# A change to a kernel

A Trainium2 kernel in Tile. Each change is traced through the code before it is run; then its result is given, and at the end why.

## The inputs

From the reference program:

~~~python
D_MODEL = 1024
BATCH = 1
SEQ = 512
DEPTH = 2
N_MIXERS = 2
N_LAYERS_A = (DEPTH + 1) // 2
N_LAYERS_B = DEPTH // 2
A_HEADS = 4
A_QK_DIM = D_MODEL // (2 * A_HEADS)
A_V_DIM = D_MODEL // A_HEADS
A_CHUNK = 128
A_HQ = A_HEADS * A_QK_DIM
A_HV = A_HEADS * A_V_DIM
A_IN_COLS = 2 * A_HQ + 2 * A_HV + 2 * A_HEADS
B_HEADS = 8
B_HEAD_DIM = D_MODEL // (2 * B_HEADS)
B_V_DIM = 2 * B_HEAD_DIM
B_ROT_DIM = B_HEAD_DIM // 4
ROPE_THETA = 500000.0
Q_BLOCK = 128
B_IN_COLS = 3 * D_MODEL
N_EXPERTS = 16
N_GROUPS = 4
EXPERTS_PER_GROUP = N_EXPERTS // N_GROUPS
TOP_K = 2
D_EXPERT = 512
MOE_BLOCK = 128
EPS = 1e-6
kernel_name = "hybrid_mlstm_diffattn_grouped_moe"
_drawn_inputs = setup_inputs
def setup_inputs(seed: int = 0) -> dict:
    key = jax.random.key(seed)
    ks = jax.random.split(key, 24)
    f32 = jnp.float32
    nrm = lambda k, shape, s: jax.random.normal(k, shape, f32) * s
    offs = jax.random.randint(ks[2], (BATCH, 1), 0, 4096, dtype=jnp.int32)
    positions = offs + jnp.arange(SEQ, dtype=jnp.int32)[None, :]
    f_bias = jnp.linspace(3.0, 6.0, A_HEADS, dtype=f32)[None, :] + nrm(ks[8], (N_LAYERS_A, A_HEADS), 0.1)
    i_bias = nrm(ks[9], (N_LAYERS_A, A_HEADS), 0.1)
    return {
        "x": nrm(ks[0], (BATCH, SEQ, D_MODEL), 1.0),
        "c": nrm(ks[1], (BATCH, D_MODEL), 1.0),
        "positions": positions,
        "norm1": 1.0 + nrm(ks[3], (DEPTH, D_MODEL), 0.02),
        "norm2": 1.0 + nrm(ks[4], (DEPTH, D_MODEL), 0.02),
        "w_ada": nrm(ks[5], (DEPTH, D_MODEL, 6 * D_MODEL), 0.5 * D_MODEL ** -0.5),
        "b_ada": nrm(ks[6], (DEPTH, 6 * D_MODEL), 0.02),
        "a_w_in": nrm(ks[7], (N_LAYERS_A, D_MODEL, A_IN_COLS), D_MODEL ** -0.5),
        "a_b_if": jnp.concatenate([i_bias, f_bias], axis=-1),
        "a_h_norm": 1.0 + nrm(ks[10], (N_LAYERS_A, A_HV), 0.02),
        "a_w_out": nrm(ks[11], (N_LAYERS_A, A_HV, D_MODEL), A_HV ** -0.5),
        "b_w_in": nrm(ks[12], (N_LAYERS_B, D_MODEL, B_IN_COLS), D_MODEL ** -0.5),
        "b_q_norm": 1.0 + nrm(ks[13], (N_LAYERS_B, B_HEAD_DIM), 0.02),
        "b_k_norm": 1.0 + nrm(ks[14], (N_LAYERS_B, B_HEAD_DIM), 0.02),
        "b_lam_q1": nrm(ks[15], (N_LAYERS_B, B_HEAD_DIM), 0.1),
        "b_lam_k1": nrm(ks[16], (N_LAYERS_B, B_HEAD_DIM), 0.1),
        "b_lam_q2": nrm(ks[17], (N_LAYERS_B, B_HEAD_DIM), 0.1),
        "b_lam_k2": nrm(ks[18], (N_LAYERS_B, B_HEAD_DIM), 0.1),
        "b_o_norm": 1.0 + nrm(ks[19], (N_LAYERS_B, B_V_DIM), 0.02),
        "b_w_out": nrm(ks[20], (N_LAYERS_B, D_MODEL, D_MODEL), D_MODEL ** -0.5),
        "w_router": nrm(ks[21], (D_MODEL, N_EXPERTS), D_MODEL ** -0.5),
        "router_bias": nrm(ks[22], (N_EXPERTS,), 0.01),
        "moe_w_gu": nrm(ks[23], (DEPTH, N_EXPERTS, D_MODEL, 2 * D_EXPERT), D_MODEL ** -0.5),
        "moe_w_down": nrm(jax.random.fold_in(key, 99), (DEPTH, N_EXPERTS, D_EXPERT, D_MODEL), D_EXPERT ** -0.5),
    }
def setup_inputs(seed=0):
    import zlib
    import numpy as np
    out = dict(_drawn_inputs(seed))
    spreads = {}
    factors = {'norm1': 2.78,
     'a_h_norm': 3.254,
     'b_q_norm': 8.0,
     'b_k_norm': 8.0,
     'b_lam_q1': 2.977,
     'b_lam_k1': 3.399,
     'b_lam_q2': 3.238,
     'b_lam_k2': 4.015,
     'b_o_norm': 5.079}
    for name, (base, spread) in spreads.items():
        noise = np.random.default_rng([zlib.crc32(name.encode()), seed]).standard_normal(out[name].shape)
        drawn = base * np.exp(spread * noise) if base else spread * noise
        out[name] = __import__('jax').numpy.asarray(drawn.astype(out[name].dtype))
    for name, factor in factors.items():
        out[name] = (out[name] * factor).astype(out[name].dtype)
    return out
~~~

## The kernel

This version passes the check below. Parts that the changes do not touch are left out, as marked.

~~~python
import math
from contextlib import ExitStack, nullcontext
from itertools import chain, islice
import numpy as np
import concourse.bass as bass
import concourse.tile as tile
from concourse import mybir
from concourse.bass import ds
from concourse._compat import with_exitstack
F32 = mybir.dt.float32
F32R = mybir.dt.float32r
BF16 = mybir.dt.bfloat16
I32 = mybir.dt.int32
AF = mybir.ActivationFunctionType
ALU = mybir.AluOpType
AX = mybir.AxisListType
PSUM = bass.MemoryType.PSUM
DRAM = bass.MemoryType.DRAM
P = 128
S = 512
D = 1024
NT = S // P
NK = D // P
EPS = 1e-6
NEG = -1e30
AH = 4
ADV = 256
AQK = 512
BH = 8
BHD = 64
ROPE_HALF = 8
ROPE_THETA = 500000.0
NE = 16
# ... lines 34 to 39 stand in the diff
N_EARLY = 3, 5
N_LAST = 1, 0
MAGIC = 12582912.0
C1 = 6.28125
C2 = float(np.float32(np.round((2 * math.pi - C1) * 2.0 ** 18) * 2.0 ** -18))
C3 = float(np.float32(2 * math.pi - C1 - C2))
@with_exitstack
def trunk(ctx, tc, x, c, positions, norm1, norm2, w_ada, b_ada, a_w_in, a_b_if, a_h_norm, a_w_out,
          b_w_in, b_q_norm, b_k_norm, b_lam_q1, b_lam_k1, b_lam_q2, b_lam_k2, b_o_norm, b_w_out,
          w_router, router_bias, moe_w_gu, moe_w_down, out, upto=99):
    nc = tc.nc
    V, A, T, G, SP = nc.vector, nc.scalar, nc.tensor, nc.gpsimd, nc.sync
    const = ctx.enter_context(tc.tile_pool(name="const", bufs=1))
    raws = ctx.enter_context(tc.tile_pool(name="raws", bufs=N_RAW))
    wsp = ctx.enter_context(tc.tile_pool(name="wsp", bufs=3))
    small = ctx.enter_context(tc.tile_pool(name="small", bufs=2))
    dram = ctx.enter_context(tc.tile_pool(name="dram", bufs=1, space=DRAM))
# ... lines 57 to 59 left out
    def mm_tile(name):
        return ps_mm.tile([P, 512], F32, tag="mm", name=name)
    def y_tile(name):
        return ps_y.tile([P, 512], F32, tag="y", name=name)
    def t_tile(name):
        return ps_t.tile([P, 512], F32, tag="t", name=name)
    queue = []
    clock = [0, 0]
    def later(delay, fn):
        clock[1] += 1
        queue.append((clock[0] + delay * 1.5, clock[1], fn))
# ... lines 71 to 76 left out
        for _ in range(most):
# ... lines 78 to 90 left out
    start = wsp.tile([P, 4, P], F32, tag="whi", name="start")
    crow, vrow, vrow2, jp = start[0:NK, 0], start[:, 1], start[0:16, 2], start[:, 3]
    SP.dma_start(crow, c.rearrange("o (r p) -> (o r) p", p=P))
    xt = []
# ... lines 95 to 101 left out
    def past(dst):
        G.iota(dst, pattern=[[1, P]], base=0, channel_multiplier=-1, allow_small_or_imprecise_dtypes=True)
    ident = const.tile([P, P], F32, name="ident")
    before = const.tile([P, P], BF16, name="before")
# ... lines 106 to 109 left out
    nhalf = const.tile([P, 16], F32, name="nhalf")
    V.memset(nhalf, -0.5)
    past(jp)
    V.tensor_scalar(ident, jp, 0.0, None, op0=ALU.is_equal)
    V.tensor_scalar(before, jp, 0.0, None, op0=ALU.is_gt)
    pc = t_tile("pc")
    T.transpose(pc[:, 0:NK], crow, ident[0:NK, 0:NK])
    cact = const.tile([P, NK], F32, name="cact")
    A.activation(cact, pc[:, 0:NK], AF.Silu)
    pv = t_tile("pv")
    T.transpose(pv[:, 0:112], vrow[0:112, :], ident[0:112, 0:112])
    T.transpose(pv[:, 112:128], vrow2, ident[0:16, 0:16])
    vcol = const.tile([P, P], F32, name="vcol")
    V.tensor_copy(vcol, pv[:, 0:P])
    badc = vcol[:, 0:96].rearrange("p (l j k) -> p l j k", l=2, j=6)
    n1c = vcol[:, 96:112].rearrange("p (l k) -> p l k", l=2)
    n2c = vcol[:, 112:128].rearrange("p (l k) -> p l k", l=2)
    wrt = const.tile([P, NK, NE], F32, name="wrt")
# ... lines 128 to 135 stand in the diff
    swr = const.tile([P, NE], F32, name="swr")
    slot = const.tile([P, P], F32, name="slot")
    h2ds, yds = [], []
    for l in range(2):
        h2ds.append(dram.tile([S, D], F32, name=f"h2d{l}"))
        yds.append(dram.tile([2 * S, D], F32, name=f"yd{l}"))
    def hold(dst, kt=NK - 1):
        G.tensor_copy(dst, mod[0:dst.shape[0], 0, 0, kt:kt + 1])
    def moe_constants():
        ints = dict(allow_small_or_imprecise_dtypes=True)
        hold(wrt[:, 0, 0:1])
        hold(rbias[:, 0:1])
        SP.dma_start(wrt, w_router.rearrange("(k p) e -> p k e", p=P))
        SP.dma_start(rbias, router_bias.rearrange("(o e) -> o e", o=1).to_broadcast([P, NE]))
# ... lines 150 to 157 stand in the diff
            G.iota(mq[:, :, :, 1], pattern=[[0, 2], [P, 2]], base=2 * P * q - OOB, channel_multiplier=1, **ints)
        G.iota(slot, pattern=[[1, P]], base=0, channel_multiplier=0, **ints)
    loads, last = [], []
    def load(src, a, n, name, where=None, after=None):
        pool, tag, bufs = where or (raws, "raw", N_RAW)
        raw = pool.tile([P, a, n], F32, tag=tag, name=name, bufs=bufs)
        if after is not None:
            G.tensor_copy(raw[:, 0, 0:1], after)
        with tc.issue_after(last[0].ins) if last else nullcontext():
            loads.append(SP.dma_start(raw, src))
        return raw
    def split(raw, a, n, name, on=V):
        hi = wsp.tile([P, a, n], F32R, tag="whi", name=name + "h")
        lo = wsp.tile([P, a, n], F32R, tag="wlo", name=name + "l", bufs=N_LO)
        A.activation(hi, raw, AF.Copy)
        on.tensor_tensor(lo, raw, hi.bitcast(F32), op=ALU.subtract)
        return hi, lo
    def triple(p0, p1, xh, xl, hi, lo, first, last):
        hi, lo = hi.rearrange("p o n -> p (o n)"), lo.rearrange("p o n -> p (o n)")
        order = [(ps, n, i) for i in range(3) for n, ps in enumerate((p0, p1))]
        for ps, n, i in sorted(order, key=lambda o: o[1]) if last else order:
            w = (hi, lo, hi)[i][:, n * 512:(n + 1) * 512]
            T.matmul(ps, (xh, xh, xl)[i], w, start=first and i == 0, stop=last and i == 2)
    wk = lambda w: w.rearrange("(k p) n -> p k n", p=P)
    room = [None, 2, []]
    mod = const.tile([P, 2, 6, NK], F32, name="mod")
    def ada(l, j):
# ... lines 185 to 187 left out
        for ch in range(4):
            raw = load(wk(w_ada[l, ch * 256:(ch + 1) * 256, j * D:(j + 1) * D]), 2, D, f"ada{l}{j}{ch}")
# ... lines 190 to 212 left out
    def ada_half(hf, where):
        accs = []
        for i, j in enumerate((1, 0)):
            acc = room[0].tile([P, D], F32, tag="acc", name=f"acc0{j}{hf}", bufs=2)
            accs.append(acc)
            for ch in range(2):
                raw = load(wk(w_ada[0, ch * 512:(ch + 1) * 512, j * D + hf * 512:j * D + (hf + 1) * 512]), 4, 512,
# ... lines 220 to 225 left out
                for n in range(2):
                    part = acc[:, n * 512:(n + 1) * 512]
                    V.scalar_tensor_tensor(part, raw[:, 2 + n], c[2 + n], part, op0=ALU.mult, op1=ALU.add)
            V.tensor_tensor(acc[:, 0:512], acc[:, 0:512], acc[:, 512:], op=ALU.add)
        def sums():
# ... lines 231 to 241 left out
        V.tensor_tensor(a, a, nrm, op=ALU.mult)
        return a
    def rowbcast(dst, col):
        for hf in range(2):
# ... lines 246 to 254 left out
    def normed_T(l, t, pool, junk, dst, rows, bank):
        ss = small.tile([P, 1], F32, tag="ss", name=f"ss{l}{t}", bufs=4)
        A.activation(junk, xt[t], AF.Square, accum_out=ss)
        r = rstd_of(ss, 1, D, f"r{l}{t}")
        ps = [bank(f"hT{l}{t}{hf}") for hf in range(2)]
        for kt in range(NK):
            T.transpose(ps[kt // 4][:, kt % 4 * P:(kt % 4 + 1) * P], xt[t][:, kt * P:(kt + 1) * P], ident)
        row = rows[t // 2][:, t % 2 * P:(t % 2 + 1) * P]
# ... lines 263 to 265 left out
        for hf in range(2):
# ... lines 267 to 281 left out
        V.tensor_tensor(lo, x, hi.bitcast(F32), op=ALU.subtract)
# ... lines 283 to 289 left out
        for kt in range(NK):
# ... lines 291 to 298 left out
        ps = t_tile(name)
# ... lines 300 to 304 left out
        V.tensor_tensor(dlo, pv3, dhi.bitcast(F32), op=ALU.subtract)
    def rows_to_T(row, dhi, dlo, name):
        for hf in range(2):
            half_to_T(row, hf, *(d[:, hf * 4:hf * 4 + 4] for d in (dhi, dlo)), f"{name}{hf}")
    def strip(w, col0, name, mix, n=512, first=None):
        a = 1024 // n
        for k0 in range(0, NK, 2 * a):
            raw = load(wk(w[k0 * P:(k0 + 2 * a) * P, col0:col0 + n]), 2 * a, n, f"{name}w{k0}",
# ... lines 313 to 316 left out
    def proj_rows(at, w, col0, evac, name, mix, n=512, by_token=False):
        ps = [mm_tile(f"{name}p{t}")[:, 0:n] for t in range(NT)]
# ... lines 319 to 339 left out
        ps = [mm_tile(f"{name}p{h}") for h in range(4)]
# ... lines 341 to 354 left out
        ps = {(t, n): mm_tile(f"po{l}{t}{n}") for t in ts for n in range(2)}
        parts = {}
# ... lines 357 to 368 left out
        for ch in range(4):
# ... lines 370 to 388 left out
        at = lambda t, kt: [x[:, t * P:(t + 1) * P] for x in channels(h, kt)]
# ... lines 390 to 665 left out
        for nm, w in (("q", b_q_norm), ("k", b_k_norm)):
# ... lines 667 to 684 left out
    def attention(outer, mods):
# ... lines 686 to 688 left out
        at = lambda t, kt: [p[:, kt] for p in tokens(h, t)]
        with ExitStack() as st:
# ... lines 691 to 710 left out
            turns, turned = [], set()
            pending = {(j, h0): nh for j in range(NT) for h0, nh in TURNS}
            def evac_qk(t, ps, dst, tab, wc, h0, nh):
                ng, n = 2 * nh, nh * P
                take("qrow", 3)
                row = pool.tile([P, 512], F32, tag="qrow", name="qrow", bufs=3)[:, 0:n]
# ... lines 717 to 762 left out
            def probs_T(j, h, p0, mx):
# ... lines 764 to 769 left out
                aT = pool.tile([P, S], F32, tag="aT", name=f"aTs{j}{h}", bufs=2)
# ... lines 771 to 802 left out
                o32 = pool.tile([P, S], F32, tag="aT", name="o32", bufs=2)[:, 0:n]
# ... lines 804 to 831 left out
    def ranks(pool, dst, v, n):
        shape = [P, n, EPG, EPG]
        other, own = v[:, :, None, :].to_broadcast(shape), v[:, :, :, None].to_broadcast(shape)
        gt, eq = (pool.tile(shape, F32, tag=f"{nm}{n}", name=nm, bufs=1) for nm in ("gt", "eq"))
        V.tensor_tensor(eq, other, own, op=ALU.is_equal)
        V.tensor_tensor(gt, other, own, op=ALU.is_gt)
        V.tensor_tensor(eq, eq, left[:, None].to_broadcast(shape), op=ALU.mult)
        V.tensor_tensor(gt, gt, eq, op=ALU.add)
        V.tensor_reduce(dst, gt, axis=AX.X, op=ALU.add)
    def route(l, ahead, pool, h2d):
        a2 = modscale(l, 4, n2c[:, l], f"a2_{l}")
        arow, srow = (pool.tile([P, D], F32, name=n) for n in ("arow", "srow"))
        V.tensor_tensor(awr, wrt, a2[:, :, None].to_broadcast([P, NK, NE]), op=ALU.mult)
        pss = y_tile("pssw")
        for kt in range(NK):
            T.matmul(pss[:, 0:NE], mod[:, l, 3, kt:kt + 1].to_broadcast([P, P]), wrt[:, kt], start=kt == 0,
                     stop=kt == NK - 1)
        V.tensor_copy(swr, pss[:, 0:NE])
        for n, (row, col) in enumerate(((arow, a2), (srow, mod[:, l, 3]))):
            if l:
                rowbcast(row, col)
# ... lines 853 to 865 stand in the diff
            h2 = pool.tile([P, D], F32, name=f"h2{t}") if t < 2 else xgs[t - 2]
            xT = pool.tile([P, NK, P], F32, tag="h2T", name=f"x2T{t}", bufs=2)
            for n in range(2):
                cols = slice(n * 512, (n + 1) * 512)
                G.tensor_tensor(h2[:, cols], xt[t][:, cols], arow[:, cols], op=ALU.mult)
            ss = small.tile([P, 1], F32, tag="ss", name=f"sse{l}{t}", bufs=4)
            A.activation(xT.rearrange("p k t -> p (k t)"), xt[t], AF.Square, accum_out=ss)
            rst[t] = rstd_of(ss, 1, D, f"re{l}{t}")
            later(1, lambda: turn(t, xT, h2))
        def turn(t, xT, h2):
            for hf in range(2):
                ps = (t_tile if t < 2 else mm_tile)(f"x2T{t}{hf}")
                for k in range(4):
                    kt = hf * 4 + k
                    T.transpose(ps[:, k * P:(k + 1) * P], xt[t][:, kt * P:(kt + 1) * P], ident)
                if hf or t > 1:
                    A.activation(xT[:, hf * 4:hf * 4 + 4], ps.rearrange("p (k t) -> p k t", k=4), AF.Copy)
                else:
                    V.tensor_copy(xT[:, 0:4], ps.rearrange("p (k t) -> p k t", k=4))
            later(1, lambda: logits(t, xT, h2))
# ... lines 886 to 899 stand in the diff
        def rows(t, h2):
            V.scalar_tensor_tensor(h2, h2, rst[t], srow, op0=ALU.mult, op1=ALU.add)
            G.dma_start(h2d[t * P:(t + 1) * P, :], h2)
        def choose(q):
            r3 = lambda n: pool.tile([P, 2, NE], F32, tag=n, name=n, bufs=2)
            sc, bs, rk = (r3(n) for n in ("sc", "bs", "rk"))
            for n in range(2):
                V.scalar_tensor_tensor(sc[:, n], psr[q][:, n * NE:(n + 1) * NE], rst[2 * q + n], swr, op0=ALU.mult,
                                       op1=ALU.add)
            A.activation(sc, sc, AF.Sigmoid)
            V.tensor_tensor(bs, sc, rbias[:, None, :].to_broadcast([P, 2, NE]), op=ALU.add)
# ... lines 911 to 916 left out
            V.tensor_reduce(gs.rearrange("p t g -> p (t g)"), pairs, axis=AX.X, op=ALU.max)
# ... lines 918 to 926 left out
        def place(q, sc, oh):
# ... lines 928 to 939 left out
            V.tensor_tensor(told, oh4[:, :, None, :].to_broadcast([P, 4, 2, NE]),
                            marks[:, q][:, :, :, None].to_broadcast([P, 4, 2, NE]), op=ALU.mult)
            tmp = pool.tile([P, 2, 2, NE], F32, tag="tmp4", name="tmp4", bufs=1)
            tmp4 = tmp.rearrange("p k t e -> p (k t) e")
            V.tensor_tensor(tmp, psp[:, None, 0:2 * NE].rearrange("p o (t e) -> p o t e", t=2).to_broadcast(
                [P, 2, 2, NE]), oh, op=ALU.mult)
            V.tensor_reduce(pk[:, q], tmp4, axis=AX.X, op=ALU.add)
            hot = small.tile([P, 4, P], F32R, tag="sel", name="hot", bufs=1)
            psl = y_tile(f"psl{q}")[:, 0:2 * NE]
            for n in range(4):
                V.tensor_scalar(hot[:, n], slot, pk[:, q, n:n + 1], None, op0=ALU.is_equal)
                T.matmul(psl, hot[:, n], told[:, n].rearrange("p c e -> p (c e)"), start=n == 0, stop=n == 3)
# ... lines 952 to 966 stand in the diff
            V.tensor_tensor(tmp, sc[:, None].to_broadcast([P, 2, 2, NE]), oh, op=ALU.mult)
            V.tensor_reduce(w, tmp4, axis=AX.X, op=ALU.add)
            rt = pool.tile([P, 2], F32, tag="rt", name="rt", bufs=2)
            V.tensor_tensor(rt, w[:, 0:2], w[:, 2:4], op=ALU.add)
            V.reciprocal(rt, rt)
            for k in range(2):
                V.tensor_tensor(w[:, 2 * k:2 * k + 2], w[:, 2 * k:2 * k + 2], rt, op=ALU.mult)
            V.tensor_tensor(tmp4, eidx[:, None, :].to_broadcast([P, 4, NE]), oh.rearrange("p k t e -> p (k t) e"),
                            op=ALU.mult)
            V.tensor_reduce(eid[:, q], tmp4, axis=AX.X, op=ALU.add)
            shares = pool.tile([P, 4, NE], F32, tag="shares", name="shares", bufs=1)
            V.tensor_tensor(shares, oh.rearrange("p k t e -> p (k t) e"), w[:, :, None].to_broadcast([P, 4, NE]),
                            op=ALU.mult)
            psg = y_tile(f"psg{q}")[:, 0:NE]
            for n in range(4):
                T.matmul(psg, hot[:, n].bitcast(F32), shares[:, n], start=n == 0, stop=n == 3)
            if q == 0:
# ... lines 984 to 1016 stand in the diff
            if e + 1 < NE:
                yield from (gu(e + 1, 0), gu(e + 1, 1))
# ... lines 1019 to 1040 stand in the diff
        def weights(ch):
            fetch.more()
# ... lines 1043 to 1048 stand in the diff
                for k in range(2):
                    kt = ch * 2 + k
                    hi, lo = split(raw(k), 1, D, f"gus{nm}{kt}")
                    triple(pg, pu, *xs[kt], hi, lo, kt == 0, kt == NK - 1)
                    if meanwhile and kt == NK - 2:
                        meanwhile()
        def pieces(parts, n):
            return [slice(i * n // parts, (i + 1) * n // parts) for i in range(parts)]
        def activate(state, nm, parts=1):
            _, pg, pu = state
            act = pool.tile([P, DE], F32, tag="act", name="act" + nm)
            for cols in pieces(parts, DE):
                A.activation(act[:, cols], pg[:, cols], AF.Silu)
                V.tensor_tensor(act[:, cols], act[:, cols], pu[:, cols], op=ALU.mult)
            return act
        def act_T(act, nm, parts=1):
            ahi = pool.tile([P, 4, P], F32R, tag="ahi", name="ahi" + nm)
            alo = pool.tile([P, 4, P], F32R, tag="alo", name="alo" + nm)
            ps = t_tile("aT" + nm)
            pv3 = ps.rearrange("p (k t) -> p k t", k=4)
            for ks in pieces(parts, 4):
                for k in range(4)[ks]:
                    T.transpose(pv3[:, k], act[:, k * P:(k + 1) * P], ident)
                in_parts(ahi[:, ks], alo[:, ks], pv3[:, ks])
            return ahi, alo
        def project_down(ahi, alo, part, nm):
            py = [y_tile("py0" + nm), y_tile("py1" + nm)]
            for ch in range(2):
                raw = part(ch)
                for k in range(2):
                    kt = ch * 2 + k
                    hi, lo = split(raw(k), 1, D, f"dns{nm}{kt}")
                    triple(py[0], py[1], ahi[:, kt], alo[:, kt], hi, lo, kt == 0, kt == 3)
            return py
        def yo_tile(nm):
            return pool.tile([P, D], F32, tag="yo", name="yo" + nm, bufs=3)
        def scatter(yo, irow):
            si = G.indirect_dma_start(out=yd[:, :], out_offset=bass.IndirectOffsetOnAxis(ap=irow, axis=0),
                                      in_=yo, in_offset=None, bounds_check=2 * S - 1, oob_is_err=False)
            for o in scattered:
                tc.declare_no_dep(si.ins, o.ins, reason="each assignment has a row of its own")
            return si
        def block(e, b, nm):
            msk = pool.tile([P, 8], F32, tag="msk", name="msk")
            mk = pool.tile([P, 8, 3], F32, tag="mk", name="mk")
            at = pool.tile([P, 8], F32, tag="at", name="at")
            flat = lambda v: v.rearrange("p q n -> p (q n)")
            V.tensor_scalar(msk, flat(eid), e, None, op0=ALU.is_equal)
            V.tensor_scalar(at, flat(pk), b, None, op0=ALU.subtract)
            V.tensor_tensor(mk[:, :, 0:2], marks.rearrange("p q n c -> p (q n) c"),
                            msk[:, :, None].to_broadcast([P, 8, 2]), op=ALU.mult)
            V.tensor_tensor(mk[:, :, 2], flat(gw), msk, op=ALU.mult)
            ps = t_tile("psb" + nm)
            for n in range(8):
                hot = pool.tile([P, P], F32, tag="hotf", name="hotf")
                V.tensor_scalar(hot, slot, at[:, n:n + 1], None, op0=ALU.is_equal)
                T.matmul(ps[:, 0:3], hot, mk[:, n], start=n == 0, stop=n == 7)
            ls = pool.tile([P, 3, 1], F32, name="lsb" + nm)
            lf = pool.tile([P, 2, 1], F32, name="lfb" + nm)
            rows = pool.tile([P, 2], I32, tag="rows", name="rows" + nm)
            V.tensor_copy(ls, ps[:, 0:3].rearrange("p (c o) -> p c o", o=1))
            V.tensor_scalar(lf, ls[:, 0:2], float(OOB), None, op0=ALU.add)
            V.tensor_copy(rows, lf[:, :, 0])
            zero = yo_tile("z" + nm)
            G.memset(zero, 0.0)
            si = scatter(zero, rows[:, 0:1])
            return si, rows[:, 1:2], (ls[:, 2], lf[:, 1])
        def results(py, gate, token, nm):
            sel = small.tile([P, NT, P], F32R, tag="sel", name="sel" + nm, bufs=1)
            for t in range(NT):
                V.tensor_scalar(sel[:, t], slot, float(t * P), token, op0=ALU.add, op1=ALU.is_equal)
            yo = yo_tile(nm)
            hi = wsp.tile([P, D], F32R, tag="whi", name=f"yoh{nm}")
            lo = wsp.tile([P, D], F32R, tag="wlo", name=f"yol{nm}", bufs=N_LO)
            for n in range(2):
                cols = slice(n * 512, (n + 1) * 512)
                V.scalar_tensor_tensor(yo[:, cols], py[n], gate, grow[:, cols], op0=ALU.mult, op1=ALU.mult)
                in_parts(hi[:, cols], lo[:, cols], yo[:, cols])
            return sel, hi, lo
        def add_to_tokens(sel, hi, lo, nm, banks):
            for t in range(NT):
                terms = [(sel[:, t], hi), (sel[:, t], lo)]
                for n in range(2):
                    cols = slice(n * 512, (n + 1) * 512)
                    ps = banks[t](f"pc{nm}{t}{n}")
                    for i, (w, v) in enumerate(terms):
                        T.matmul(ps, w, v[:, cols], start=i == 0, stop=i == len(terms) - 1)
                    V.tensor_tensor(xt[t][:, cols], xt[t][:, cols], ps, op=ALU.add)
# ... lines 1137 to 1149 stand in the diff
                cur = start("o")
                part = lambda w, ch: lambda k: load(
                    wk(w[l, ds(er, 1), ch * 256 + k * P:ch * 256 + (k + 1) * P, :].rearrange("o k n -> (o k) n")),
                    1, D, f"wo{ch}{k}", (pool, "yo", 3))
                for hf in range(2):
                    turn(cur, xgs[1], hf, "o")
                gate_up(cur, lambda ch: part(moe_w_gu, ch), (0, 1, 2, 3), "o")
                py = project_down(*act_T(activate(cur, "o"), "o"), lambda ch: part(moe_w_down, ch), "o")
                add_to_tokens(*results(py, *place, "o"), "o", [t_tile] * NT)
                V.tensor_scalar(trip, trip, 1.0, None, op0=ALU.add)
# ... lines 1160 to 1209 stand in the diff
    def dump():
        for t in range(NT):
            SP.dma_start(out[0, t * P:(t + 1) * P, :], xt[t])
    def layer(l, w_out, st):
        if True:
            outer = st.enter_context(tc.tile_pool(name=f"outer{l}", bufs=1, side="right"))
            grow = lambda: outer.tile([P, D], F32, tag="grow", name=f"grow{l}")
            mods = modulation_parts(l)
            mixer = (mlstm, attention)[l](outer, mods)
            ops = next(mixer)
            g1 = grow()
            rowbcast(g1, mod[:, l, 2])
            todo, kept = [], []
            if l:
                out_proj(l, 0, g1, *ops, w_out, kept, mods, todo.append)
            for _ in chain(mods, mixer):
# ... lines 1226 to 1228 left out
            early, ahead = (st.enter_context(tc.tile_pool(name=f"{n}{l}", bufs=1)) for n in ("early", "ahead"))
            fetch = Prefetch(l, early, ahead, outer)
            with tc.tile_pool(name=f"rt{l}", bufs=1, side="right") as pool:
# ... lines 1232 to 1258 left out
def kernel(**inputs):
# ... lines 1260 to 1263 left out
    for name in _INS:
        a = np.ascontiguousarray(inputs[name])
        arrays[f"in_{name}_dram"] = a
        args.append(nc.dram_tensor(f"in_{name}_dram", a.shape, mybir.dt.from_np(a.dtype), kind="ExternalInput").ap())
    for i, (shape, dtype) in enumerate(_OUTS):
        dt = mybir.dt.from_np(np.dtype(dtype))
        args.append(nc.dram_tensor(f"out_{i}_dram", shape, dt, kind="ExternalOutput").ap())
# ... lines 1271 to 1275 left out
~~~

## The check

Each version is built for the chip and then run in the instruction-level simulator with its race detector on. The run must end, and the outputs must be finite and agree with the reference within bounds. A version can fail by a data race, a semaphore race, a deadlock, NaN or inf, wrong values, a read of memory that it has not written, or a refusal by the build. The simulator fills memory that was never written with NaN and refuses most reads of bytes that still belong to an earlier tile. Tile gives a tile its slot at its first write; tiles of one tag take their slots in the order in which the code first writes them, while other ready work may be reordered; a deadlock over slots is found when the kernel is built.

## Change 1, to the kernel above

~~~diff
--- before.py
+++ after.py
@@ -34,6 +34,11 @@
 EPG = 4
 DE = 512
 OOB = 2048
+NS = 3
+NBIG = 1
+ND = NE - NS
+NSM = ND - NBIG
+CS = 64
 N_RAW = 4
 N_RAW2 = 7
 N_LO = 2
@@ -128,8 +133,10 @@
     rbias = const.tile([P, NE], F32, name="rbias")
     eidx = const.tile([P, NE], F32, name="eidx")
     left = const.tile([P, EPG, EPG], F32, name="left")
-    jidx = const.tile([P, 8, NE], F32, name="jidx")
-    full = const.tile([1, NT - 1, NE], F32, name="full")
+    jidx = const.tile([P, 16, NE], F32, name="jidx")
+    full = const.tile([1, NT, NE], F32, name="full")
+    twin = const.tile([CS, P], F32, name="twin")
+    hoff = const.tile([P, 1], F32, name="hoff")
     marks = const.tile([P, 2, NT, 2], F32, name="marks")
     gw = const.tile([P, 2, NT], F32, name="gw")
     awr = const.tile([P, NK, NE], F32, name="awr")
@@ -150,8 +157,12 @@
         G.iota(eidx, pattern=[[1, NE]], base=0, channel_multiplier=0, **ints)
         G.iota(left, pattern=[[1, EPG], [-1, EPG]], base=0, channel_multiplier=0, **ints)
         V.tensor_scalar(left, left, 0.0, None, op0=ALU.is_gt)
-        G.iota(jidx, pattern=[[1, 8], [0, NE]], base=0, channel_multiplier=0, **ints)
-        G.iota(full, pattern=[[P, NT - 1], [0, NE]], base=P, channel_multiplier=0, **ints)
+        G.iota(jidx, pattern=[[1, 16], [0, NE]], base=0, channel_multiplier=0, **ints)
+        G.iota(full, pattern=[[P, NT], [0, NE]], base=0, channel_multiplier=0, **ints)
+        V.tensor_copy(twin[:, 0:CS], ident[0:CS, 0:CS])
+        V.tensor_copy(twin[:, CS:], ident[0:CS, 0:CS])
+        V.memset(hoff[0:CS], 2.0 * OOB)
+        V.memset(hoff[CS:], 2.0 * OOB + 1.0)
         for q in range(2):
             mq = marks[:, q].rearrange("p (k t) c -> p k t c", k=2)
             G.iota(mq[:, :, :, 0], pattern=[[1, 2], [2 * P, 2]], base=4 * P * q - OOB, channel_multiplier=2, **ints)
@@ -853,13 +864,22 @@
             else:
                 later(4 + 2 * n, lambda row=row, col=col: rowbcast(row, col))
         eid, pk = (ahead.tile([P, 2, NT], F32, name=n) for n in ("eid", "pk"))
-        lst = ahead.tile([P, 2, NE], I32, name="lst")
+        lst = ahead.tile([P, 2, NS], I32, name="lst")
         count = ahead.tile([P, NE], F32, name="count")
         past = ahead.tile([1, 1], I32, name="past")
+        exc = ahead.tile([P, NE], F32, name="exc")
+        lstd = ahead.tile([P, 2, ND], I32, name="lstd")
+        ids = ahead.tile([1, ND], I32, name="ids")
+        gates = ahead.tile([P, NS + ND], F32, name="gates")
+        rows2 = ahead.tile([P, NSM], I32, name="rows2")
+        twins = ahead.tile([P, 3, NSM], F32, name="twins")
+        dyn = slice(NS, NE)
         ohb = pool.tile([P, NT, NE], BF16, name="ohb")
         xgs = [ahead.tile([P, D], F32, name=f"xg{i}") for i in range(2)]
-        sums = pool.tile([P, 2 * NE], F32, name="sums")
-        sg = ahead.tile([P, NE], F32, name="sg")
+        cols = pool.tile([P, 4, NE], F32, name="cols")
+        sums = cols[:, 0:2].rearrange("p c e -> p (c e)")
+        sg = cols[:, 2]
+        byrank = pool.tile([P, 3, ND], F32, name="byrank")
         psr, rst = {}, {}
         g4 = lambda v: v.rearrange("p t (g e) -> p (t g) e", e=EPG)
         def tile_done(t):
@@ -886,14 +906,9 @@
         def logits(t, xT, h2):
             if t % 2 == 0:
                 psr[t // 2] = y_tile(f"psr{t}")
-            ps = t_tile(f"psr{t}")
+            ps = psr[t // 2][:, (t % 2) * NE:(t % 2 + 1) * NE]
             for kt in range(NK):
-                T.matmul(ps[0:NE, 0:P], awr[:, kt], xT[:, kt], start=kt == 0, stop=kt == NK - 1)
-            lT = pool.tile([NE, P], F32, tag="lT", name=f"lT{t}", bufs=2)
-            A.activation(lT, ps[0:NE, 0:P], AF.Copy)
-            later(1, lambda: logits_T(t, lT, h2))
-        def logits_T(t, lT, h2):
-            T.transpose(psr[t // 2][:, (t % 2) * NE:(t % 2 + 1) * NE], lT, ident[0:NE, 0:NE])
+                T.matmul(ps, xT[:, kt], awr[:, kt], start=kt == 0, stop=kt == NK - 1)
             if t % 2:
                 choose(t // 2)
             later(4, lambda: rows(t, h2))
@@ -952,15 +967,54 @@
             if q == 0:
                 V.tensor_copy(sums, psl)
             else:
-                V.scalar_tensor_tensor(lst.rearrange("p c e -> p (c e)"), psl, float(OOB), sums, op0=ALU.add,
-                                       op1=ALU.add)
+                V.scalar_tensor_tensor(lst, psl.rearrange("p (c e) -> p c e", c=2)[:, :, 0:NS], float(OOB),
+                                       cols[:, 0:2, 0:NS], op0=ALU.add, op1=ALU.add)
                 V.tensor_copy(count, psp[:, 2 * NE:3 * NE])
-                over = pool.tile([1, NT - 1, NE], F32, name="over")
-                V.tensor_tensor(over, count[0:1, None, :].to_broadcast([1, NT - 1, NE]), full, op=ALU.is_gt)
-                nb = pool.tile([1, 1], F32, name="npast")
-                V.tensor_reduce(nb, over.rearrange("p b e -> p (b e)"), axis=AX.X, op=ALU.add)
-                V.tensor_copy(past, nb)
+                V.tensor_tensor(sums, sums, psl, op=ALU.add)
             later(1, lambda: weigh(q, sc, oh, tmp, hot))
+            if q:
+                order()
+        def order():
+            square = [P, ND, ND]
+            work = pool.tile([P, NK * P], F32, tag="h2T", name="work", bufs=2)
+            N2 = ND * ND
+            perm, turned = (work[:, i * N2:(i + 1) * N2].rearrange("p (r e) -> p r e", r=ND) for i in range(2))
+            turned = turned[0:1]
+            later(1, lambda: by_rank(perm, work[:, 2 * N2:5 * N2]))
+            key = pool.tile([P, ND], F32, name="key")
+            rk = pool.tile([P, ND], F32, name="rank")
+            V.scalar_tensor_tensor(key, count[:, dyn], float(NE), eidx[:, dyn], op0=ALU.mult, op1=ALU.subtract)
+            V.tensor_tensor(perm, key[:, None, :].to_broadcast(square), key[:, :, None].to_broadcast(square),
+                            op=ALU.is_gt)
+            V.tensor_reduce(rk, perm, axis=AX.X, op=ALU.add)
+            V.tensor_scalar(exc[:, 0:NS], count[:, 0:NS], -float(P), None, op0=ALU.add)
+            big = pool.tile([P, ND], F32, name="big")
+            V.tensor_scalar(big, rk, float(NBIG), -float(P - CS), op0=ALU.is_lt, op1=ALU.mult)
+            V.scalar_tensor_tensor(exc[:, dyn], count[:, dyn], -float(CS), big, op0=ALU.add, op1=ALU.add)
+            over = pool.tile([1, NT, NE], F32, name="over")
+            V.tensor_tensor(over, exc[0:1, None, :].to_broadcast([1, NT, NE]), full, op=ALU.is_gt)
+            nb = pool.tile([1, 1], F32, name="npast")
+            V.tensor_reduce(nb, over.rearrange("p b e -> p (b e)"), axis=AX.X, op=ALU.add)
+            V.tensor_copy(past, nb)
+            V.tensor_tensor(perm, rk[:, None, :].to_broadcast(square), eidx[:, 0:ND, None].to_broadcast(square),
+                            op=ALU.is_equal)
+            idf = pool.tile([1, ND], F32, name="idf")
+            V.tensor_tensor(turned, perm[0:1], eidx[0:1, None, dyn].to_broadcast([1, ND, ND]), op=ALU.mult)
+            V.tensor_reduce(idf, turned, axis=AX.X, op=ALU.add)
+            V.tensor_copy(ids, idf)
+        def by_rank(perm, moved):
+            cube = [P, 3, ND, ND]
+            moved = moved.rearrange("p (c r e) -> p c r e", c=3, r=ND)
+            V.tensor_tensor(moved, cols[:, 0:3, None, dyn].to_broadcast(cube), perm[:, None].to_broadcast(cube),
+                            op=ALU.mult)
+            V.tensor_reduce(byrank, moved, axis=AX.X, op=ALU.add)
+            V.tensor_scalar(lstd, byrank[:, 0:2], float(OOB), None, op0=ALU.add)
+            V.tensor_copy(gates[:, 0:NS], sg[:, 0:NS])
+            V.tensor_copy(gates[:, NS:], byrank[:, 2])
+            ps = y_tile("twins")[:, 0:3 * NSM].rearrange("p (c r) -> p c r", c=3)
+            T.matmul(ps, twin, byrank[0:CS, :, NBIG:], start=True, stop=True)
+            V.tensor_scalar(rows2, ps[:, 0], 2.0, hoff, op0=ALU.mult, op1=ALU.add)
+            V.tensor_copy(twins, ps)
         def weigh(q, sc, oh, tmp, hot):
             w = gw[:, q]
             tmp4 = tmp.rearrange("p k t e -> p (k t) e")
@@ -984,33 +1038,45 @@
                 V.tensor_copy(sg, psg)
             else:
                 V.tensor_tensor(sg, sg, psg, op=ALU.add)
-        return tile_done, xgs, lst, count, past, pk, eid, sg
-    def overflow_blocks(pool, count, trip):
+        return tile_done, xgs, lst, lstd, ids, gates, rows2, twins, count, exc, past, pk, eid
+    def overflow_blocks(pool, count, exc, trip):
         nb = pool.tile([P, NE], F32, name="nb")
         cum = pool.tile([P, NE], F32, name="cum")
         gt = pool.tile([P, NE], F32, name="gt")
-        V.tensor_scalar(nb, count, float(P), None, op0=ALU.is_gt)
-        for q in (2, 3):
-            V.tensor_scalar(gt, count, float(q * P), None, op0=ALU.is_gt)
+        V.tensor_scalar(nb, exc, 0.0, None, op0=ALU.is_gt)
+        for q in (1, 2, 3):
+            V.tensor_scalar(gt, exc, float(q * P), None, op0=ALU.is_gt)
             V.tensor_tensor(nb, nb, gt, op=ALU.add)
         V.tensor_tensor_scan(cum, ones_f[:, 0:NE], nb, 0.0, op0=ALU.mult, op1=ALU.add)
-        le = pool.tile([P, 8, NE], F32, name="le")
-        V.tensor_tensor(le, cum[:, None, :].to_broadcast([P, 8, NE]), jidx, op=ALU.is_le)
-        eb = pool.tile([P, 2, 8], F32, name="eb")
+        le = pool.tile([P, 16, NE], F32, tag="act", name="le")
+        V.tensor_tensor(le, cum[:, None, :].to_broadcast([P, 16, NE]), jidx, op=ALU.is_le)
+        eb = pool.tile([P, 2, 16], F32, name="eb")
         V.tensor_reduce(eb[:, 0], le, axis=AX.X, op=ALU.add)
-        V.tensor_tensor(le, le, nb[:, None, :].to_broadcast([P, 8, NE]), op=ALU.mult)
+        V.tensor_tensor(le, le, nb[:, None, :].to_broadcast([P, 16, NE]), op=ALU.mult)
         V.tensor_reduce(eb[:, 1], le, axis=AX.X, op=ALU.add)
         V.scalar_tensor_tensor(eb[:, 1], eb[:, 1], -1.0, jidx[:, :, 0], op0=ALU.mult, op1=ALU.add)
         V.tensor_scalar(eb[:, 1], eb[:, 1], 1.0, None, op0=ALU.add)
-        now = pool.tile([P, 8], F32, name="now")
+        now = pool.tile([P, 16], F32, name="now")
         mine = pool.tile([P, 2], F32, name="mine")
         V.tensor_scalar(now, jidx[:, :, 0], trip, None, op0=ALU.is_equal)
-        V.tensor_tensor(eb, eb, now[:, None, :].to_broadcast([P, 2, 8]), op=ALU.mult)
+        V.tensor_tensor(eb, eb, now[:, None, :].to_broadcast([P, 2, 16]), op=ALU.mult)
         V.tensor_reduce(mine, eb, axis=AX.X, op=ALU.add)
-        return mine
-    def sequence(l):
-        gu = lambda e, c: wk(moe_w_gu[l, e, c * 256:(c + 1) * 256, :])
-        dn = lambda e, c: wk(moe_w_down[l, e, c * 256:(c + 1) * 256, :])
+        off = pool.tile([P, 1], F32, name="off")
+        V.tensor_tensor(cum, count, exc, op=ALU.subtract)
+        V.scalar_tensor_tensor(cum, eidx, mine[:, 0:1], cum, op0=ALU.is_equal, op1=ALU.mult)
+        V.tensor_reduce(off, cum, axis=AX.X, op=ALU.add)
+        V.scalar_tensor_tensor(off, mine[:, 1:2], float(P), off, op0=ALU.mult, op1=ALU.add)
+        return mine, off
+    def sequence(l, ids):
+        at = {}
+        def rows_of(w, e, c):
+            if e < NS:
+                return wk(w[l, e, c * 256:(c + 1) * 256, :])
+            if e not in at:
+                at[e] = SP.value_load(ids[0][0:1, e - NS:e - NS + 1], min_val=0, max_val=NE - 1)
+            return wk(w[l, ds(at[e], 1), c * 256:(c + 1) * 256, :].rearrange("o k n -> (o k) n"))
+        gu = lambda e, c: rows_of(moe_w_gu, e, c)
+        dn = lambda e, c: rows_of(moe_w_down, e, c)
         yield from (gu(0, 0), gu(0, 1))
         for e in range(NE):
             yield from (gu(e, 2), gu(e, 3))
@@ -1019,22 +1085,99 @@
             yield from (dn(e, 0), dn(e, 1))
     class Prefetch:
         def __init__(self, l, early, ahead, outer):
-            self.parts, self.n, self.ready = sequence(l), 0, []
+            self.ids = []
+            self.parts, self.n, self.ready = sequence(l, self.ids), 0, []
             self.outer = [(outer, f"h{c}{i}", 1) for i in range(2) for c in "hl"]
             self.slots = [(early if i < N_EARLY[l] else ahead, f"raw2{i}", 1) for i in range(N_RAW2)] + self.outer[:2] + [None] * N_RAW + self.outer[2:]
         def more(self, n=1, after=None):
             for part in islice(self.parts, n):
                 self.ready.append(load(part, 2, D, f"we{self.n}", self.slots[self.n % len(self.slots)], after))
                 self.n += 1
-    def moe(l, pool, grow, fetch, xgs, lst, count, past, pk, eid, sg):
+    def moe(l, pool, grow, fetch, xgs, lst, lstd, ids, gates, rows2, twins, count, exc, past, pk, eid):
         h2d, yd = h2ds[l], yds[l]
-        def gather(itok, xg):
-            G.indirect_dma_start(out=xg, out_offset=None, in_=h2d[:, :],
-                                 in_offset=bass.IndirectOffsetOnAxis(ap=itok, axis=0),
+        ydh = yd.rearrange("r (h d) -> (r h) d", h=2)
+        fetch.ids.append(ids)
+        FIRST = NS + NBIG
+        lists = lambda c, e: lst[:, c, e:e + 1] if e < NS else lstd[:, c, e - NS:e - NS + 1]
+        def gather(itok, xg, n=P):
+            G.indirect_dma_start(out=xg[0:n], out_offset=None, in_=h2d[:, :],
+                                 in_offset=bass.IndirectOffsetOnAxis(ap=itok[0:n], axis=0),
                                  bounds_check=S - 1, oob_is_err=False)
-        def start(nm):
-            return [], mm_tile("pg" + nm), mm_tile("pu" + nm)
+        def rows_in(e):
+            gather(lists(1, e), xgs[e % 2], P if e < FIRST else CS)
+        def start(nm, few=False):
+            return ([], mm_tile("pg" + nm)) if few else ([], mm_tile("pg" + nm), mm_tile("pu" + nm))
+        def turn_few(state, xg, e, nm):
+            ps = t_tile(f"xT{nm}")
+            for k in range(NK):
+                T.transpose(ps[:, k * CS:(k + 1) * CS], xg[0:CS, k * P:(k + 1) * P], ident[0:CS, 0:CS])
+            x = pool.tile([P, NK, CS], F32, tag=f"xh{(e + 1) % 2}", name="xf" + nm)
+            A.activation(x, ps.rearrange("p (k t) -> p k t", k=NK), AF.Copy)
+            state[0].append(x)
+        def gate_up_few(state, part, chunks, nm, meanwhile=None):
+            (x,), pgu = state
+            for ch in chunks:
+                raw = part(ch)
+                for k in range(2):
+                    kt = ch * 2 + k
+                    w = raw(k).rearrange("p o (g h c) -> p (o g) h c", g=2, h=2)
+                    for hf in range(2):
+                        T.matmul(pgu[hf * CS:(hf + 1) * CS].rearrange("p (g c) -> p g c", g=2), x[:, kt], w[:, :, hf],
+                                 start=kt == 0, stop=kt == NK - 1)
+                    if meanwhile and kt == NK - 2:
+                        meanwhile()
+        def activate_few(state, nm):
+            _, pgu = state
+            act = pool.tile([P, DE // 2], F32, tag="act", name="act" + nm)
+            A.activation(act, pgu[:, 0:256], AF.Silu)
+            V.tensor_tensor(act, act, pgu[:, 256:512], op=ALU.mult)
+            return act
+        def act_T_few(act, nm):
+            ps = t_tile("aT" + nm)
+            for c in range(2):
+                T.transpose(ps[:, c * P:(c + 1) * P], act[:, c * P:(c + 1) * P], ident)
+            aT = pool.tile([P, 2, P], F32, tag="ahi", name="aT" + nm)
+            A.activation(aT, ps[:, 0:2 * P].rearrange("p (c t) -> p c t", c=2), AF.Copy)
+            return aT
+        def project_down_few(aT, part, nm):
+            py = y_tile("py" + nm)
+            for ch in range(2):
+                raw = part(ch)
+                for k in range(2):
+                    w = raw(k)
+                    for hf in range(2):
+                        T.matmul(py[hf * CS:(hf + 1) * CS], aT[:, k, ch * CS:(ch + 1) * CS],
+                                 w[:, 0, hf * 512:(hf + 1) * 512], start=ch + k == 0, stop=ch + k == 2)
+            return py
+        def weighted_few(py, e):
+            yo = pool.tile([P, 512], F32, tag="yo", name=f"yo{e}", bufs=3)
+            V.scalar_tensor_tensor(yo, py, twins[:, 2, e - FIRST:e - FIRST + 1], grow2, op0=ALU.mult, op1=ALU.mult)
+            return yo
+        def keep_few(py, e):
+            si = G.indirect_dma_start(out=ydh, out_offset=bass.IndirectOffsetOnAxis(
+                ap=rows2[:, e - FIRST:e - FIRST + 1], axis=0), in_=weighted_few(py, e), in_offset=None,
+                bounds_check=4 * S - 1, oob_is_err=False)
+            for o in scattered:
+                tc.declare_no_dep(si.ins, o.ins, reason="each assignment has a row of its own")
+            scattered.append(si)
+        def add_few(py, e, banks):
+            yo = weighted_few(py, e)
+            sel = pool.tile([P, NT, P], F32, tag=f"xl{e % 2}", name=f"self{e}")
+            for t in range(NT):
+                V.tensor_scalar(sel[:, t], slot, float(t * P - OOB), twins[:, 1, e - FIRST:e - FIRST + 1], op0=ALU.add,
+                                op1=ALU.is_equal)
+            for t in range(NT):
+                ps = [banks[t](f"pcf{e}{t}{hf}") for hf in range(2)]
+                for hf in range(2):
+                    T.matmul(ps[hf], sel[hf * CS:(hf + 1) * CS, t], yo[hf * CS:(hf + 1) * CS], start=True, stop=True)
+                for hf in range(2):
+                    x = xt[t][:, hf * 512:(hf + 1) * 512]
+                    V.tensor_tensor(x, x, ps[hf], op=ALU.add)
         def turn(state, xg, hf, nm):
+            if len(state) == 2:
+                if hf == 0:
+                    turn_few(state, xg, int(nm[1:]), nm)
+                return
             xhi, xlo = (pool.tile([P, 4, P], F32R, tag=f"x{c}{hf}", name=f"x{c}{hf}{nm}") for c in "hl")
             half_to_T(xg, hf, xhi, xlo, f"xT{nm}{hf}")
             state[0].extend((xhi[:, k], xlo[:, k]) for k in range(4))
@@ -1043,6 +1186,8 @@
             raw = fetch.ready.pop(0)
             return lambda k: raw[:, k:k + 1]
         def gate_up(state, part, chunks, nm, meanwhile=None):
+            if len(state) == 2:
+                return gate_up_few(state, part, chunks, nm, meanwhile)
             xs, pg, pu = state
             for ch in chunks:
                 raw = part(ch)
@@ -1137,13 +1282,11 @@
         def overflow():
             trip = pool.tile([P, 1], F32, name="trip")
             V.memset(trip, 0.0)
-            nblk = nc.values_load(past[0:1, 0:1], min_val=0, max_val=7)
+            nblk = nc.values_load(past[0:1, 0:1], min_val=0, max_val=15)
             mi = pool.tile([1, 1], I32, name="mi")
-            off = pool.tile([P, 1], F32, name="off")
             with tc.For_i(0, nblk, 1):
-                mine = overflow_blocks(pool, count, trip)
+                mine, off = overflow_blocks(pool, count, exc, trip)
                 V.tensor_copy(mi, mine[0:1, 0:1])
-                V.tensor_scalar(off, mine[:, 1:2], float(P), None, op0=ALU.mult)
                 er = SP.value_load(mi[0:1, 0:1], min_val=0, max_val=NE - 1)
                 _, itok, place = block(mine[:, 0:1], off, "o")
                 gather(itok, xgs[1])
@@ -1160,50 +1303,62 @@
                 V.tensor_copy(lst[:, :, 0:2], lst[:, :, 0:2])
         def combine():
             for t in range(NT):
-                yk = load(yd[t * 2 * P:(t + 1) * 2 * P, :].rearrange("(p k) d -> p k d", k=2), 2, D, f"yk{t}",
-                          fetch.outer[t])
+                src = yd[t * 2 * P:(t + 1) * 2 * P, :].rearrange("(p k) d -> p k d", k=2)
                 for k in range(2):
-                    V.tensor_tensor(xt[t], xt[t], yk[:, k], op=ALU.add)
-            last[:] = loads[-1:]
+                    yk = wsp.tile([P, D], F32, tag="whi", name=f"yk{t}{k}")
+                    loads.append(SP.dma_start(yk, src[:, k]))
+                    V.tensor_tensor(xt[t], xt[t], yk, op=ALU.add)
         def keep(py, e):
             yo = yo_tile(f"e{e}")
             for n in range(2):
                 cols = slice(n * 512, (n + 1) * 512)
-                V.scalar_tensor_tensor(yo[:, cols], py[n], sg[:, e:e + 1], grow[:, cols], op0=ALU.mult, op1=ALU.mult)
-            scattered.append(scatter(yo, lst[:, 0, e:e + 1]))
+                V.scalar_tensor_tensor(yo[:, cols], py[n], gates[:, e:e + 1], grow[:, cols], op0=ALU.mult, op1=ALU.mult)
+            scattered.append(scatter(yo, lists(0, e)))
         scattered = []
-        gather(lst[:, 1, 0:1], xgs[0])
+        rows_in(0)
         overflow()
         fetch.more(N_LAST[l], lst[:, 0, 0:1])
         cur = start("e0")
         for hf in range(2):
             turn(cur, xgs[0], hf, "e0")
-        gather(lst[:, 1, 1:2], xgs[1])
+        rows_in(1)
         gate_up(cur, weights, (0, 1), "e0")
+        late = []
         for e in range(NE):
             nm, nx, nxt = f"e{e}", f"e{e + 1}", None
+            few = e >= FIRST
+            if e == FIRST:
+                grow2 = pool.tile([P, 512], F32, tag="alo", name="grow2")
+                for hf in range(2):
+                    A.activation(grow2[hf * CS:(hf + 1) * CS], grow[hf * CS:(hf + 1) * CS, hf * 512:(hf + 1) * 512],
+                                 AF.Copy)
             if e + 1 < NE:
-                nxt, xg = start(nx), xgs[(e + 1) % 2]
+                nxt, xg = start(nx, e + 1 >= FIRST), xgs[(e + 1) % 2]
                 turn(nxt, xg, 0, nx)
                 if e + 2 < NE:
-                    gather(lst[:, 1, e + 2:e + 3], xgs[e % 2])
-            gate_up(cur, weights, (2, 3), nm, (lambda: keep(py, e - 1)) if 0 < e < NE - 1 else None)
-            act = activate(cur, nm, 1 if nxt else 2)
+                    rows_in(e + 2)
+            gate_up(cur, weights, (2, 3), nm, late.pop(0) if late else None)
+            act = activate_few(cur, nm) if few else activate(cur, nm)
             if nxt:
                 gate_up(nxt, weights, (0,), nx)
                 turn(nxt, xg, 1, nx)
-            aT = act_T(act, nm, 1 if nxt else 2)
+            aT = act_T_few(act, nm) if few else act_T(act, nm)
             if nxt:
                 gate_up(nxt, weights, (1,), nx)
-            py = project_down(*aT, weights, nm)
-            if e + 2 == NE:
-                keep(py, e)
+            py = project_down_few(aT, weights, nm) if few else project_down(*aT, weights, nm)
+            if e >= NE - 2:
+                add_few(py, e, (mm_tile, mm_tile, mm_tile, mm_tile) if e < NE - 1 else (mm_tile, mm_tile, y_tile, t_tile))
+            elif e == NE - 3:
+                keep_few(py, e)
                 combine()
+            else:
+                late.append(lambda py=py, e=e: (keep_few if e >= FIRST else keep)(py, e))
             cur = nxt
             if e == 1:
-                si, _, place = block(float(NE - 1), 0.0, f"e{NE - 1}")
-                scattered.append(si)
-        add_to_tokens(*results(py, *place, nm), nm, (mm_tile, mm_tile, y_tile, t_tile))
+                zero = yo_tile("zero")
+                G.memset(zero, 0.0)
+                for r in (NE - 2, NE - 1):
+                    scattered.append(scatter(zero, lists(0, r)))
         if l == 1:
             for t in range(NT):
                 SP.dma_start(out[0, t * P:(t + 1) * P, :], xt[t])
~~~

### Trace

1. The hunks, in order.
 - Constants: `NS = 3`, `NBIG = 1`, `ND = 13`, `NSM = 12`, `CS = 64`.
 - Const tiles: `jidx` grows to 16 rows, `full` to 4; `twin` [64,128] and `hoff` [128,1] are new.
 - `moe_constants`: iotas for the new sizes (`full` from base 0), plus fills of `twin` and `hoff`.
 - `route`: `lst` shrinks to 3 experts; new `exc`, `lstd`, `ids`, `gates`, `rows2`, `twins`; `sums` and `sg` become views of `cols`.
 - `logits`: matmuls go straight into the `psr` bank with operands swapped.
 - `place`/`order`/`by_rank`: rank experts by count, permute lists, and use tag `h2T` and a `y` bank.
 - `overflow_blocks`: takes `exc`, 16 trips, returns `off`.
 - `sequence`/`Prefetch`: weights chosen by a register from `ids`.
 - `moe`: 64-token path for ranks 4 to 15, half-row scatters, `add_few`, changed `overflow`, `combine`, `keep` and main loop.

2. Does `psr` survive two accumulation groups in one bank? `start=kt == 0` for t=1 clears written-bits over the bank and quadrants, not the data, as the Trainium skill's PSUM page states. The t=0 group of eight matmuls is issued whole before t=1, and none of its matmuls accumulates afterwards. Its sums at columns 0..15 stay; t=1 fills 16..31. The shapes agree: `xT[:, kt]` is [128 ch,128 tok] and `awr[:, kt]` is [128,16].

3. Does `work` fit and hold the ranks? N2 = 169; `perm`, `turned` and `moved` end at 5*169 = 845 of 1024 floats. Under `h2T` it takes a slot after xT3, once xT2 has been consumed. The key is count*16 - e, which is distinct; `rk` counts larger keys. Then `perm[r,e] = (rk[e] == r)`, and `by_rank` sums over e. `weigh(1)` is queued before `by_rank` at the same delay, so `cols[:, 2]` is complete under the name `sg`. `cols[:, 3]` is never read.

4. Are the doubled rows right? `twin` copies partitions 0..63 of `byrank` to both halves. `rows2 = 2*(row - 2048) + 4096 + h` equals 2*row+h, and an empty slot gives at least 4096, past `4 * S - 1`, so it is dropped. `hoff` is 4096 in the lower half and 4097 in the upper. This closes.

5. Does the 64-token arithmetic close? In `gate_up_few`, `pgu` partitions hf*64.. receive gate and up columns hf*256..+255. The two halves sit in different quadrants, so their starts do not disturb each other. After the transposes, `aT[p, c, hf*64+tok]` is activation column hf*256+c*128+p. `project_down_few` uses `aT[:, k, ch*64:...]` against rows ch*256+k*128+p, which matches. `ch + k` runs 0,1,1,2: one start and one stop.

6. Does `add_few` mix row tiles in a bank? hf=0 contracts over partitions 0..63 into `ps[0]` and hf=1 over 64..127 into `ps[1]`, two separate tiles and therefore separate banks. The comparison `slot + t*128 - 2048 == twins[:, 1]` agrees with the offset marks. Closed.

7. How are tokens past capacity counted? Dynamic experts get `exc = count - 64` (rank 0: count - 128); static ones count - 128. `over` compares with 0,128,256,384, so a small expert with count 70 has exc 6 and adds one block to `past`. In `overflow_blocks`, `nb` = 1 for it. The trip count and `nb` agree.

8. Which slots does that block cover? Take that expert as the first with overflow, trip 0. `cum` is inclusive, so `le[0,e]` is 1 only for earlier experts with cum 0; their nb is 0. `eb[:, 1]` becomes 0*-1 + 0 = 0. The next line, still present, is `V.tensor_scalar(eb[:, 1], eb[:, 1], 1.0, None, op0=ALU.add)`, so `mine[:, 1]` = 1. In the old code this 1 was the block number: `off` = 1*128, the first slot past the first 128.

9. Now the new lines: `cum = count - exc` = 64, kept where `eidx == mine[:, 0:1]`, reduced into `off` = 64. Then `off = mine[:, 1:2] * 128 + off` = 128 + 64 = 192. The main loop handles slots 0..63 only, since `rows_in` gathers `CS` rows and `twin` reads `byrank[0:CS]`. The first uncovered slot is 64, yet the block covers 192..319. For a static expert with count 140, `off` = 128 + 128 = 256 instead of 128. Could the +1 be cancelled elsewhere? `jidx` has base 0, and `overflow` no longer changes `off` before `block(mine[:, 0:1], off, "o")`. Nothing cancels it.

10. What becomes of slots 64..69? In `block`, `at = pk - 192` is negative, so no `hot` column matches and `ls` is 0. `lf` is 2048 and the zero scatter drops every row. The gate is 0 and the token is out of range, so `results` adds nothing. Their rows of `yd` were to be zeroed here, since the contribution goes straight to `xt`. Does any other writer reach them? `keep` and `keep_few` scatter only the listed 128 or 64 slots; the `zero` scatters cover ranks NE-2 and NE-1. No. `yd` is a fresh DRAM tile per layer.

11. `combine` then loads all 1024 rows, `SP.dma_start(yk, src[:, k])`, and adds each to `xt[t]`. A row never written holds the simulator's NaN fill.

12. Do counts exceed 64 with these inputs? 512 tokens times 2 over 16 experts average exactly 64. Twelve small ranks have room for 64 each; avoiding every overflow needs all twelve at or below 64 and the rest at or below 128. With random routing and a shared shift from `swr`, some second- or third-ranked dynamic expert above 64 is nearly certain.

13. The rest briefly: dynamic weight parts start at sequence index 16, and `ids` joins `fetch.ids` at entry to `moe`; how far prefetch runs earlier is left out. `late` holds one closure at a time and is emptied by rank 13's `gate_up`, before `combine`.

14. Weighing: the block offset is one full block too far, independent of schedule. Its first visible effect should be NaN from unwritten `yd` rows entering `xt`; the lost contributions alone would show as wrong values. A report as an unwritten read is the nearer alternative. The forecast is NaN.

Verdict before the run: it produces NaN or inf (chance of passing: 5 in 100).

### Result

The version produced NaN or inf.

~~~text
NonfiniteError: yd0_125 has 13312 nan elements, 10.15625%
~~~

## Trying a fix

Steps 8 to 11 found it. In `yd0_125`, 13312 NaN elements are 13 rows of 1024; 10.15625% makes the read 128 rows, the size of one `src[:, k]`. The kept `+ 1.0` on `eb[:, 1]` must go, since `count - exc` now supplies the base.

~~~diff
--- before.py
+++ after.py
@@ -1056,5 +1056,4 @@
         V.tensor_reduce(eb[:, 1], le, axis=AX.X, op=ALU.add)
         V.scalar_tensor_tensor(eb[:, 1], eb[:, 1], -1.0, jidx[:, :, 0], op0=ALU.mult, op1=ALU.add)
-        V.tensor_scalar(eb[:, 1], eb[:, 1], 1.0, None, op0=ALU.add)
         now = pool.tile([P, 16], F32, name="now")
         mine = pool.tile([P, 2], F32, name="mine")
~~~

Block numbers now count from 0, so `off` is 64 or 128 for an expert's first extra block and 128 more for each next one. The blocks meet the main loop's slots without a gap, and every `yd` row gets a write. No tile or space is added. What remains is a second fault behind the NaN, such as a race around `combine` or wrong values in layer 1; the printed code shows none. Chance of passing: 84 in 100.

The patched version passed the check.

By the code, with the `+ 1.0` gone the overflow blocks start where the main loop's slots end. The pass bears that out, and the check found no race or wrong value behind the NaN; the patched version was not run on a chip. The patch cures the fault, adds no order and gives up no part of the change. The printed code shows no second place to mend. How many overflow blocks ran, the passing message does not tell.

## Why change 1 failed

The deciding rule is arithmetic in the code: a block must start at the first slot that the main loop leaves. In the earlier passing kernel the 1 did that work, because each expert had the same capacity of 128 and `off` was `mine[:, 1:2]` times 128. Once `count - exc` carries the capacity, the block number has to count from 0. By the code a chip would be harmed too (not run): the assignments that belong to an expert's first extra block lose their expert result, and, where no zero scatter reaches their `yd` rows, whatever those DRAM rows hold is added to `xt`.

The trace in hindsight. Steps 8 to 11 decided it, and they hold. The whole-row NaN agrees with step 11 and settles step 12, whose "nearly certain" overflow was an estimate. Step 13 left the early prefetch on lines not printed; the patched version, which differs only by the deleted line, ran through it. The check stopped at NaN in `yd0`, so neither a NaN in `xt` nor a spread into layer 1 was shown by the run.

To carry over. When a change adds an explicit base offset for work already covered, check whether an older constant in the index arithmetic already skipped that work. Run the first overflow trip with real counts and see which slots nothing writes.
